# A change to a kernel

A Trainium2 kernel in raw Bass. Each change is traced through the code before it is run; then its result is given, and at the end why.

## The inputs

From the reference program:

~~~python
D_MODEL = 1024
BATCH = 1
SEQ = 128
DEPTH = 1
DEC_BATCH = 1
DEC_SEQ = 512
PAST_LEN = 128
GRID_W = 64
RMS_EPS = 1e-6
DN_HEADS = 8
DN_DK = 128
DN_DV = 128
DN_WK = DN_HEADS * DN_DK
DN_WV = DN_HEADS * DN_DV
DN_CONV = 3
DN_CHUNK = 64
NA_HEADS = 8
NA_HD = 64
NA_W = NA_HEADS * NA_HD
NA_KR = 8
NA_KC = 16
NA_QCB = 16
NA_SLAB = 32
NA_NCB = GRID_W // NA_QCB
FFN_HIDDEN = -(-8 * D_MODEL // (3 * 256)) * 256
OFF_Z = 2 * DN_WK + DN_WV
OFF_BETA = OFF_Z + DN_WV
OFF_A = OFF_BETA + 2 * DN_HEADS
OFF_NA = OFF_A + 2 * DN_HEADS
OFF_GATE = OFF_NA + 3 * NA_W
N_IN = OFF_GATE + 2 * D_MODEL
kernel_name = 'hybrid_deltanet_natten_dit_step'
_drawn_inputs = setup_inputs
def setup_inputs(seed: int = 0) -> dict:
    key = jax.random.key(seed)
    ks = jax.random.split(key, 26)
    f32 = jnp.float32
    D = D_MODEL
    def nrm(k, shape, s):
        return jax.random.normal(k, shape, f32) * s
    dt = jnp.exp(jax.random.uniform(ks[13], (DEPTH, 2, DN_HEADS), f32, math.log(1e-3), math.log(1e-1)))
    return {
        'x_prompt': nrm(ks[0], (BATCH, SEQ, D), 1.0),
        'x_sample': nrm(ks[1], (DEC_BATCH, DEC_SEQ, D), 1.0),
        'c': nrm(ks[2], (DEC_BATCH, D), 1.0),
        'cache_na_k': nrm(ks[3], (DEC_BATCH, DEPTH, PAST_LEN, NA_HEADS, NA_HD), 1.0),
        'cache_na_v': nrm(ks[4], (DEC_BATCH, DEPTH, PAST_LEN, NA_HEADS, NA_HD), 1.0),
        'state_dn': nrm(ks[5], (DEC_BATCH, DEPTH, 2, DN_HEADS, DN_DK, DN_DV), DN_DK ** -0.5),
        'c_ctx': nrm(ks[6], (D,), 1.0),
        'w_ada': nrm(ks[7], (DEPTH, D, 6 * D), 0.5 * D ** -0.5),
        'b_ada': nrm(ks[8], (DEPTH, 6 * D), 0.02),
        'norm1_g': 1.0 + nrm(ks[9], (DEPTH, D), 0.02),
        'w_in': nrm(ks[10], (DEPTH, D, N_IN), D ** -0.5),
        'dn_conv': nrm(ks[11], (DEPTH, DN_CONV, 2 * DN_WK + DN_WV), DN_CONV ** -0.5),
        'dn_a_log': jnp.log(jax.random.uniform(ks[12], (DEPTH, 2, DN_HEADS), f32, 1.0, 16.0)),
        'dn_dt_bias': dt + jnp.log(-jnp.expm1(-dt)),
        'dn_norm_g': 1.0 + nrm(ks[14], (DEPTH, DN_DV), 0.02),
        'w_pa': nrm(ks[15], (DEPTH, DN_WV, D), DN_WV ** -0.5),
        'na_qnorm_g': 1.0 + nrm(ks[16], (DEPTH, NA_HD), 0.02),
        'na_knorm_g': 1.0 + nrm(ks[17], (DEPTH, NA_HD), 0.02),
        'na_rpb': nrm(ks[18], (DEPTH, NA_HEADS, 2 * NA_KR - 1, 2 * NA_KC - 1), 0.1),
        'w_pb': nrm(ks[19], (DEPTH, NA_W, D), NA_W ** -0.5),
        'w_out': nrm(ks[20], (DEPTH, D, D), D ** -0.5),
        'norm2_g': 1.0 + nrm(ks[21], (DEPTH, D), 0.02),
        'ffn_w1': nrm(ks[22], (DEPTH, D, FFN_HIDDEN), D ** -0.5),
        'ffn_w3': nrm(ks[23], (DEPTH, D, FFN_HIDDEN), D ** -0.5),
        'ffn_w2': nrm(ks[24], (DEPTH, FFN_HIDDEN, D), FFN_HIDDEN ** -0.5),
    }
def setup_inputs(seed=0):
    import zlib
    import numpy as np
    out = dict(_drawn_inputs(seed))
    spreads = {}
    factors = {'cache_na_k': 5.32,
     'cache_na_v': 3.913,
     'state_dn': 6.653,
     'dn_norm_g': 26.873,
     'na_qnorm_g': 8.0,
     'na_knorm_g': 8.21,
     'na_rpb': 64.0,
     'norm2_g': 8.0}
    for name, (base, spread) in spreads.items():
        noise = np.random.default_rng([zlib.crc32(name.encode()), seed]).standard_normal(out[name].shape)
        drawn = base * np.exp(spread * noise) if base else spread * noise
        out[name] = jnp.asarray(drawn.astype(out[name].dtype))
    for name, factor in factors.items():
        out[name] = (out[name] * factor).astype(out[name].dtype)
    return out
~~~

## The kernel

This version passes the check below. Parts that the changes do not touch are left out, as marked.

~~~python
from contextlib import ExitStack
import numpy as np
import concourse.bass as bass
from concourse import mybir
F32 = mybir.dt.float32
F32R = mybir.dt.float32r
ACT = mybir.ActivationFunctionType
ALU = mybir.AluOpType
AX = mybir.AxisListType
ds = bass.ds
P = 128
D = 1024
KD = D // P
CTX, LAT = 128, 512
TOK = LAT + CTX
NT = TOK // P
CT = LAT // P
EPS = 1e-6
H, DK = 8, 128
U = 2 * NT
# ... lines 21 to 23 left out
NA_H, NA_D = 8, 64
# ... lines 25 to 29 left out
GRID_W, ROWS = 64, 8
KR, KC = 8, 16
RPB = (2 * KR - 1) * (2 * KC - 1)
NEG = -1e30
NG, EG, NEG_EG, EK, GL, BETA = range(6)
NPRM = 6
LEVELS = (16,)
LE, GE, GT, LT, ID, ONE = range(6)
NSQ = 6
PAIRS = GT
def shape_constants():
# ... lines 41 to 53 left out
    for cb in range(GRID_W // KC):
        q = cb * KC + np.arange(P)[:, None] % KC
        key = (cb - 1) * KC + np.arange(3 * KC)[None]
        first = np.clip(q - KC // 2, 0, GRID_W - KC)
        window[:, cb] = np.where((key >= first) & (key < first + KC), 0.0, NEG)
    return squares.reshape(P, -1), levels.reshape(P, -1), window.reshape(P, -1)
class Steps:
    def __init__(self, sem, names):
        self.sem, self.names, self.at = sem, names, {n: i + 1 for i, n in enumerate(names)}
        assert len(self.at) == len(names), names
        self.n, self.next, self.owed = len(names), 0, 0
    def done(self, ins, name):
        assert self.names[self.next % self.n] == name, (self.names[self.next % self.n], name)
        ins.then_inc(self.sem, 1 + self.owed)
        self.next, self.owed = self.next + 1, 0
    def pass_to(self, name):
        while self.names[self.next % self.n] != name:
            self.next, self.owed = self.next + 1, self.owed + 1
# ... lines 72 to 79 left out
    def value(self, turn, name):
        return (turn + 1) * self.n + self.at[name]
    def after(self, name):
        return self.at[name]
def wait_apart(e, passed, *waits):
    values = [value if isinstance(value, int) else e.to_reg(value) for _, value in waits]
    e.wait_ge(passed, 1)
# ... lines 87 to 93 stand in the diff
    for s in range(NT):
        if s:
            names += [f"ks {s} {d}" for d in "fb"]
        names += [f"y {s} {d}" for d in "fb"]
# ... lines 98 to 104 stand in the diff
            names += [f"qs {s} {d}" for d in "fb"]
        names += [f"v {s} {d}" for d in "fb"]
        names += ["hi 6"] + [f"state {d}" for d in "fb"] if not s else []
    return names + ["silu q", "silu k", "square", "silu z", "silu v", "o square", "o norm", "norm"]
NE, NE_LAST = 3, 7
# ... lines 110 to 114 left out
STRIPS = {"first": (0, "k", 1, "v", "z", 2), "mid": ("q", 0, "k", 1, "v", "z", 2), "last": (0, 1, 2, 3, 4, 5, "z", 6)}
# ... lines 116 to 122 left out
def dve_steps():
# ... lines 124 to 131 stand in the diff
        names += [f"conv {n}" for n in CONV_AT[s][0]]
        names += ["lo 6"] if s == NT - 1 else []
        names += [f"S {s} {d}" for d in "fb"] if 0 < s < NT - 1 else []
# ... lines 135 to 138 left out
UNITS = [(p, hh, c) for p in range(KP) for c in range(NT) for hh in range(2)]
G = len(UNITS)
PAIRS_OF_HEADS = G // 2
def key_tiles(c):
    if c == CT:
        return [], 3 * P, (3 * P, 4 * P)
    first, last = max(c - 1, 0), min(c + 1, CT - 1)
    at = P if last - first == 1 else 0
# ... lines 147 to 249 left out
def act_ff_steps():
    names = ["up 0 0", "A21 1", "up 0 1", "A22 1", "A11 1", "A12 1", "A11 2", "A21 2", "silu 0", "T1", "T2", "A12 2", "A22 2", "T3", "T4"]
    names += ["silu 1", "A11 3", "S1 3", "S2 3", "silu 2", "A12 3", "S3 3", "S4 3", "A22 3"]
    late = ["B11 2", "D1 2"]
    for n in range(FIRST, LAST + 1):
        kind, what = TURNS[n]
        if kind == "up":
# ... lines 257 to 264 left out
            else:
                names += [f"D2 {n}", f"S3 {n + 1}", f"B21 {n}", f"D3 {n}", f"B22 {n}", f"S4 {n + 1}", f"A22 {n + 1}", f"D4 {n}"]
                late = []
# ... lines 268 to 276 left out
def dve_ff_steps():
    names = ["up 0 0", "A21 1", "up 0 1", "A22 1", "A11 1", "A12 1", "t gate", "t up", "A11 2", "A21 2", "sum T1", "sum T3", "sum T2", "sum T4"]
    names += ["hid 0", "A12 2", "A22 2", "T1", "T2", "hid 1", "A11 3", "T3", "S1 3", "S2 3", "hid 2", "A12 3", "S3 3", "T4", "S4 3", "A22 3", "sum D1 2"]
    soon, late = [], ["B11 2", "D1 2"]
    for n in range(FIRST, LAST + 1):
        more = [f"{o} {n + 1}" for o in OPERANDS] if n < LAST else []
        w = dict(zip(OPERANDS, more))
        if TURNS[n][0] == "up":
# ... lines 285 to 288 left out
            if even(n):
                names += [w["S2"], f"hid {n}", f"sum D1 {n}", *AT_HIDDEN.get(n, ()), w["S3"], w["S4"], w["A22"]]
                soon, late = [], [f"B11 {n}", f"D1 {n}"]
            elif TURNS[n + 1][0] == "up":
                names += [f"sum D2 {n}", f"sum D3 {n}", w["S2"], f"hid {n}", f"D2 {n}", f"sum D4 {n}", w["S3"], w["S4"], w["A22"]]
                soon, late = [f"D3 {n}", f"B22 {n}"], [f"B21 {n}", f"D4 {n}"]
            else:
                names += [f"sum D2 {n}", f"sum D3 {n}", f"hid {n}"]
                soon, late = [], []
# ... lines 298 to 305 left out
        for done, o in second if TURNS[n][1][1] == 1 else usual:
# ... lines 307 to 315 left out
def build(nc, A):
    top = ExitStack()
    with top:
        def sb(name, shape, stack=top, dtype=F32):
            return stack.enter_context(nc.sbuf_tensor(name, shape, dtype))
        def sem(name):
            return top.enter_context(nc.semaphore(name))
# ... lines 323 to 326 left out
        sq_c = sb("sq_c", [P, NSQ, P])
        lv_c = sb("lv_c", [P, 2 * len(LEVELS) + 2, 32])
        cols = sb("cols", [P, 160])
# ... lines 330 to 339 left out
        ps = top.enter_context(nc.psum_tensor("ps", [P, 8, 512], F32))
# ... lines 341 to 346 left out
        IDN = sq_c[:, ID, :]
# ... lines 348 to 353 left out
        PAIR = 2 * P
# ... lines 355 to 383 left out
        mods_mm = sem("mods_mm")
# ... lines 385 to 391 stand in the diff
        ba_turned = sem("ba_turned")
        ba_act = sem("ba_act")
        ba_dve = sem("ba_dve")
# ... lines 395 to 401 stand in the diff
        prm_done = sem("prm_done")
# ... lines 403 to 405 left out
        raw = {k: sem(f"raw_{k}") for k in "qkv"}
        ld_e = sem("ld_e")
        strip_e = sem("strip_e")
# ... lines 409 to 414 stand in the diff
        st_S = sem("st_S")
        slot = {"q": 0, "k": 1, "v": 2, "z": 3}
        pe_dn = Steps(sem("pe_dn"), pe_steps())
        act_dn = Steps(sem("act_dn"), act_steps())
        dve_dn = Steps(sem("dve_dn"), dve_steps())
# ... lines 420 to 482 left out
        rpb_rows_dram = nc.dram_tensor("rpb_rows_dram", (KC, NA_H * (2 * KR - 1) * 3 * KC), F32)
# ... lines 484 to 489 left out
        WH = [WAH_r[:, (2 + i) * D:(3 + i) * D].rearrange("p (k c) -> p k c", k=KD) for i in range(2)]
# ... lines 491 to 496 left out
        rows = sb("rows", [P, 2, P], start)
# ... lines 498 to 501 left out
        alog = sb("alog", [P, 2 * H], start)
        dtb = sb("dtb", [P, 2 * H], start)
# ... lines 504 to 509 left out
        diag = rstd[:, :].rearrange("p (t c) -> p t c", t=NT)
# ... lines 511 to 514 left out
        gcr = xinf[0:40, 3840:3840 + TOK]
# ... lines 516 to 518 left out
        dn = work.enter_context(ExitStack())
# ... lines 520 to 528 stand in the diff
        Sc = sb("Sc", [P, 2, P], dn)
        rv = sb("rv", [P, 4, P], dn)
# ... lines 531 to 536 stand in the diff
        Pc, Pc_r = sb_rounded("Pc", [P, U, 32], dn)
        taps = sb("taps", [P, 3, 3], dn)
        nrm = sb("nrm", [P, 2, NT], dn)
# ... lines 540 to 547 left out
        L32, Lown = Pc, Yc[:, :, 0:16]
# ... lines 549 to 558 left out
        conv = sb("conv", [P, 3, TOK + 4], dn)
        msk = sb("msk", [P, 2, P], dn)
        X64 = sb("X64", [P, NT, 64], dn)
        XT = sb("XT", [P, U, P], dn)
# ... lines 563 to 577 left out
        GQ, GK = 140, 141
# ... lines 579 to 622 left out
        late = top.enter_context(ExitStack())
# ... lines 624 to 661 left out
        def blocks_of(flat, at, n=KD // 2):
# ... lines 663 to 720 left out
        def wide(w):
# ... lines 722 to 728 left out
        def typed(t, lo=0, n=NT):
            return t.rearrange("p (d t) c -> p d t c", d=2)[:, :, lo:lo + n, :]
        @block.sync
        def _(e):
            squares_in = A["squares"].rearrange("p (a b) -> p a b", b=P)
            e.dma_start(sq_c[:, ID:ONE + 1, :], squares_in[:, ID:ONE + 1, :]).then_inc(ld_const, 16)
            for t in range(NT):
                src = A["x_sample"][0, t * P:(t + 1) * P, :] if t < CT else A["x_prompt"][0]
# ... lines 737 to 745 left out
            def ada_in(i):
                for j in range(2):
                    for kind in range(2):
                        src = w_ada[:, 4 * j:4 * j + 4, kind * D + i * PAIR:kind * D + (i + 1) * PAIR]
                        e.dma_start(WP[i][:, 4 * j:4 * j + 4, kind * PAIR:(kind + 1) * PAIR], src).then_inc(ld_wp[i][j], 16)
# ... lines 751 to 757 left out
            e.dma_start(wba[:, :, :], w_in[:, :, OFF_BETA:OFF_BETA + 4 * H]).then_inc(ld_wba, 16)
# ... lines 759 to 770 stand in the diff
            def decay_rows(h):
                e.dma_start(GCB[:, :, :], gc_dram.rearrange("(d h) c -> h d c", d=2)[ds(h, 1), :, :].rearrange("o d c -> (o d) c").partition_broadcast(P)).then_inc(ld_gc, 16)
# ... lines 773 to 775 left out
            def extra_in(h, j):
                e.wait_ge(strip_e, h * NE + (j + 1))
                e.dma_start(WE, w_in[:, :, ds(OFF_NA + EXT[h * NE + j] * P, P)]).then_inc(ld_e, 16)
            def extra_store(h, j):
                e.wait_ge(e_out, h * NE + (j + 2))
# ... lines 781 to 793 left out
            def ada_second(h):
                e.wait_ge(pe_dn.sem, pe_dn.value(h, "ada half"))
                e.dma_start(WA, w_ada[:, :, ds((18 + h * 4) * P, 2 * P)]).then_inc(ld_wa[1], 16)
            def rows_out(h):
                e.wait_ge(act_dn.sem, act_dn.value(h, "ada rows"))
                for j in range(4):
                    e.dma_start(heads_rows[32 * j + 2 * h:32 * j + 2 * h + 2, :], arow[32 * j:32 * j + 2, :]).then_inc(rows_kept, 16)
            def states_out(h):
# ... lines 802 to 807 stand in the diff
                else:
                    e.wait_ge(strip["q"], h + 2)
                    e.dma_start(LASTW[0], w_in[:, :, ds(OFF_NA + EXT[(h + 1) * NE] * P, P)]).then_inc(ld_w["q"], 16)
                extra_in(h, 1)
                extra_store(h, 0)
# ... lines 813 to 818 stand in the diff
                if strips_after_next:
# ... lines 820 to 824 left out
                else:
                    e.wait_ge(strip_e, (h + 1) * NE + 1)
                    e.dma_start(LASTW[1], w_in[:, :, ds(OFF_NA + EXT[(h + 1) * NE + 1] * P, P)]).then_inc(ld_e, 16)
# ... lines 828 to 830 left out
                strip_in(kind, 1)
# ... lines 832 to 839 stand in the diff
            e.dma_start(rpb_dram[0:1, 32 + NA_H * RPB:], zrow[:, :]).then_inc(rpb_pad, 16)
            e.dma_start(rpb_dram[0:1, 32:32 + NA_H * RPB], A["na_rpb"][0].rearrange("h a b -> (h a b)").unsqueeze(0)).then_inc(rpb_pad, 16)
            e.wait_ge(cum_mm, 1)
            e.dma_start(sq_c[:, PAIRS, :], A["squares"][:, NSQ * P:(NSQ + 1) * P]).then_inc(ld_pairs, 16)
# ... lines 844 to 849 left out
            for r in range(ROWS):
                src = rpb_rows_dram[:, :].rearrange("c (h x) -> c h x", h=NA_H)[:, :, (KR - 1 - r) * 3 * KC:(KR - 1 - r + ROWS) * 3 * KC]
# ... lines 852 to 855 left out
            last = H - 1
# ... lines 857 to 873 left out
            def bias_in(p, hh):
                e.dma_start(bias[:, hh, :, :].rearrange("p r x -> p (r x)"), rpb_table_dram[:, 2 * p + hh, :]).then_inc(ld_bias[hh], 16)
# ... lines 876 to 878 left out
            extra_store(last, 0)
            last_strip(1)
# ... lines 881 to 886 stand in the diff
                e.dma_start(f0[:, j, :], ext_dram[KP * j:KP * j + 1, :, :].rearrange("o p c -> p (o c)")).then_inc(ld_f0, 16)
            extra_store(last, 2)
# ... lines 889 to 895 left out
            e.wait_ge(pe_dn.sem, pe_dn.value(last, "Y6"))
            e.wait_ge(dve_dn.sem, dve_dn.value(last, "Y6"))
# ... lines 898 to 912 left out
            e.wait_ge(pool_dn.sem, pool_dn.value(last, "A"))
# ... lines 914 to 984 left out
            def wait(steps, name):
                e.wait_ge(steps.sem, steps.after(name))
# ... lines 987 to 1034 left out
        def _(e):
# ... lines 1036 to 1114 left out
            first, second = range(0, KD // 2), range(KD // 2, KD)
# ... lines 1116 to 1168 left out
            for d, t in ((0, CT), (1, CT), *((d, t) for d in range(2) for t in range(CT))):
                dst = ps[:, (5, 7)[d], t * P:(t + 1) * P] if t < CT else ps[:, 6, (2 + d) * P:(3 + d) * P]
# ... lines 1171 to 1174 left out
            for d in range(2):
                for t in range(NT):
                    dst = ps[32 * d:32 * d + H, t // CT, (t % CT) * P:(t % CT + 1) * P]
# ... lines 1178 to 1193 left out
            for k in range(KD):
# ... lines 1195 to 1202 left out
                    pe_dn.done(m, "norm")
# ... lines 1204 to 1210 stand in the diff
                    e.wait_ge(steps.sem, steps.value(turn, name))
                fill = [(kind, k) for kind in STRIPS[part][:-2] for k in range(KD)]
# ... lines 1213 to 1235 left out
                def sums_free(kind):
                    if kind == "z" and more:
                        e.wait_ge(raw["v"], h + 2)
                    elif kind == "z":
                        e.wait_ge(e_out, h * NE + NE_LAST)
                    elif kind == order[0]:
                        if part == "first":
                            e.wait_ge(gc_out, 1)
# ... lines 1244 to 1251 stand in the diff
                def taken_out(of):
                    if isinstance(of, str):
                        e.wait_ge(raw[of], h + 2)
                    else:
                        e.wait_ge(e_out, h * NE + (of + 2))
                def filler(queue, n):
                    for _ in range(min(n, len(queue))):
                        kind, k = queue.pop(0)
                        if k == 0:
                            sums_free(kind)
                        strip_mm(kind, k)
                gaps = ("P4", "turn P4", "Y4", "turn Y4", "P5", "turn P5", "Y5", "turn Y5", "P6", "Y6", "scan", "first")
                before = dict(zip(gaps, {
                    "first": (12, 0, 3, 1, 1, 1, 1, 0, 2, 1, 1, 1),
                    "mid": (12, 2, 2, 2, 2, 2, 2, 1, 3, 2, 1, 1),
# ... lines 1267 to 1286 stand in the diff
                        m = e.matmul(ps[g:g + 32, 5, r:r + P], one[:, u, :], other[:, u, :], start=True, stop=True, skip_group_check=True)
                    pe_dn.done(m, f"{name} wide")
# ... lines 1289 to 1292 left out
                for n in (4, 5):
                    filler(fill, before[f"P{n}"])
                    wait(dve_dn, f"X{n - 1}")
                    wait(act_dn, "L diag" if n < 5 else "L pairs")
                    if n == 4:
# ... lines 1298 to 1304 stand in the diff
                    turn_wide(f"P{n}")
                    filler(fill, before[f"Y{n}"])
                    wait(dve_dn, f"XT{n - 1}")
                    if n < 5:
                        wait(dve_dn, f"P{n}")
                    else:
                        wait(act_dn, "P5")
# ... lines 1312 to 1319 left out
                wait_apart(e, vec_out, (act_dn.sem, act_dn.value(h, "Y5")), (dve_dn.sem, dve_dn.value(h, "Y5")))
                for u in (t + d * NT for t in range(NT) for d in range(2)):
                    lo, hi, d = (0, 64, 0) if u < NT else (64, 0, 1)
# ... lines 1323 to 1326 left out
                wait_apart(e, vec_out, (act_dn.sem, act_dn.value(h, "P6")), (dve_dn.sem, dve_dn.value(h, "P6")))
                for u in (t + d * NT for t in range(NT) for d in range(2)):
                    lo, hi, d = (0, 64, 0) if u < NT else (64, 0, 1)
# ... lines 1330 to 1337 left out
                for s in range(NT):
                    tile = ((CT, CT), (0, 3), (1, 2), (2, 1), (3, 0))[s]
                    if s:
                        for d in range(2):
                            if s > 1:
                                wait(dve_dn, f"S {s - 1} {'fb'[d]}")
                            for w in range(2):
                                m = e.matmul(ps[:, 2 + d, w * P:(w + 1) * P], kq[:, tile[d], w, :], S[:, d, :], start=True, stop=True, skip_group_check=True)
                            pe_dn.done(m, f"ks {s} {'fb'[d]}")
                        filler(zfill, 1)
                    for d in range(2):
# ... lines 1349 to 1355 stand in the diff
                        u = d * NT + tile[d]
                        wait(act_dn, f"v {s} {'fb'[d]}")
                        if s:
                            wait(dve_dn, f"o {s - 1} {'fb'[d]}")
                        if s == 1:
                            wait(act_dn, f"state {'fb'[d]}")
# ... lines 1362 to 1366 left out
                def turn_o():
                    wait(act_dn, "silu z")
                    wait(dve_dn, "o normed")
                    for t in range(NT):
                        dst = ps[:, 0, t * P:(t + 1) * P] if t < CT else ps[:, 1, 0:P]
# ... lines 1372 to 1409 left out
            def wait(steps, name):
                e.wait_ge(steps.sem, steps.after(name))
# ... lines 1412 to 1717 left out
        def _(e):
# ... lines 1719 to 1769 left out
            ada_out_row(3)
# ... lines 1771 to 1777 stand in the diff
            e.wait_ge(ba_mm, 1)
# ... lines 1779 to 1785 left out
            e.activation(sp[:, 2, :, :], sp[:, 1, :, :], ACT.Exp, scale=-1.0).then_inc(ba_act, 1)
# ... lines 1787 to 1789 left out
            def silu(kind, turn):
# ... lines 1791 to 1810 left out
            def decay(turn):
# ... lines 1812 to 1820 left out
            for n in range(6):
                kind, d = (EG, EG, EK, EK, GL, GL)[n], n % 2
                src = ps[:, 4, n * 40:(n + 1) * 40].rearrange("p (t h) -> p t h", h=H)
# ... lines 1824 to 1850 left out
                e.wait_ge(pe_dn.sem, pe_dn.value(h - 1, "kq"))
                e.wait_ge(pool_dn.sem, pool_dn.value(h - 1, "A"))
# ... lines 1853 to 1865 left out
            def head(h, part):
                more = part != "last"
                def wait(steps, name, turn=h):
                    e.wait_ge(steps.sem, steps.value(turn, name))
                def big(at):
# ... lines 1871 to 1875 left out
                    src = raw_of(part, kind) if kind is not None else W[:, slot["q"], :, :]
                    dst = big_of(part, kind, first_of(h)) if kind is not None else WH[first_of(h + 1)]
# ... lines 1878 to 1892 left out
                big("2")
# ... lines 1894 to 1909 stand in the diff
                    wait(pe_dn, f"{name} wide")
# ... lines 1911 to 1922 left out
                wait(pe_dn, "ada half")
                e.wait_ge(rows_kept, h * 4 * 16)
                act_dn.done(e.activation(arow[:, 0:2 * P], ps[:, 4, 0:2 * P], ACT.Copy), "ada half")
                if part != "first":
                    strip_out(1)
                wide_out("Y4", "Y4")
# ... lines 1929 to 1934 stand in the diff
                strip_out(2)
                wide_out("Y5", "Y5 wide")
                wait(pe_dn, "Y5")
                act_dn.done(e.activation(Yc[:, :, :], ps[:, 6, 0:U * 32].rearrange("p (u c) -> p u c", u=U), ACT.Copy), "Y5")
                wait(pe_dn, "ada rows")
                act_dn.done(e.activation(arow[:, 2 * P:4 * P], ps[:, 4, 0:2 * P], ACT.Copy), "ada rows")
                big("5")
                wait(pe_dn, "P6")
# ... lines 1943 to 1998 left out
                if not more:
# ... lines 2000 to 2003 left out
                    of_heads = ps[:, 7, 272:272 + 8 * H].rearrange("p (s h c) -> p h s c", s=4, c=2)
# ... lines 2005 to 2011 stand in the diff
# ... lines 2012 to 2018 left out
# ... lines 2019 to 2025 stand in the diff
                    e.wait_ge(pe_na.sem, pe_na.after("sums c 0"))
                    act_na.done(e.activation(ss0[:, :, LAT:TOK], both_kinds(4), ACT.Ln, bias=epsc[:, 0:1], scale=1.0 / NA_D), "ln 0")
# ... lines 2028 to 2058 left out
            e.wait_ge(pool_dn.sem, pool_dn.value(H - 1, "A"))
            e.wait_ge(st_S, 16 * 2 * H + 32)
            pa_hi_of(1)
            def wait(steps, name):
                e.wait_ge(steps.sem, steps.after(name))
# ... lines 2064 to 2144 left out
            def wait(steps, name):
                e.wait_ge(steps.sem, steps.after(name))
# ... lines 2147 to 2320 left out
        def _(e):
# ... lines 2322 to 2391 left out
            exact_h(7)
# ... lines 2393 to 2399 stand in the diff
            e.memset(raws[:, :, 2 + TOK:4 + TOK], 0.0).then_inc(zero_done, 1)
            def taps_of(h):
                ctap = cols[:, CONV:CONV + 72].rearrange("p (t j h) -> p t j h", t=3, j=3)
                dve_dn.done(e.tensor_copy(taps[:, :, :], ctap[:, :, :, ds(h, 1)].rearrange("p t j o -> p t (j o)")), "taps")
# ... lines 2404 to 2409 left out
                    e.wait_ge(dve_dn.sem, dve_dn.value(turn, "taps"))
# ... lines 2411 to 2419 left out
                dve_dn.done(e.tensor_copy(prm[:, :, :], params[:, ds(h, 1), :, :].rearrange("p o k u -> p (o k) u")), "prm")
# ... lines 2421 to 2432 left out
            taps_of(0)
# ... lines 2434 to 2440 stand in the diff
            e.tensor_tensor(sp[:, 0, :, :], logits[:, :, 2 * H:4 * H], dtb[:, :].unsqueeze(1).to_broadcast([P, NT, 2 * H]), ALU.add).then_inc(ba_dve, 1)
# ... lines 2442 to 2446 left out
            e.tensor_tensor(sp[:, 2, :, :], sp[:, 3, :, :], sp[:, 1, :, :], ALU.add).then_inc(ba_dve, 1)
# ... lines 2448 to 2462 left out
            for u in range(U):
# ... lines 2464 to 2466 left out
                src = ps[:, (5, 7)[d], t * P:(t + 1) * P] if t < CT else ps[:, 6, (2 + d) * P:(3 + d) * P]
# ... lines 2468 to 2474 left out
            e.tensor_scalar(params[:, :, BETA, :], params[:, :, BETA, :], 1.0, None, ALU.add).then_inc(prm_done, 1)
# ... lines 2476 to 2478 left out
            dve_dn.pass_to("prm")
            prm_of(0)
# ... lines 2481 to 2487 stand in the diff
            def head(h, part):
                more = part != "last"
                def wait(steps, name, turn=h):
                    e.wait_ge(steps.sem, steps.value(turn, name))
                def done(m, name):
                    dve_dn.done(m, name)
# ... lines 2494 to 2545 left out
                done(e.tensor_tensor(Xc[:, :, :].rearrange("p u (b c) -> p u b c", b=2), X16.rearrange("p (u c) -> p u c", u=U).unsqueeze(2).to_broadcast([P, U, 2, 16]), own16, ALU.mult), "X3")
                def turn_x(n):
                    wait(dve_dn, f"X{n}")
                    for q in range(4):
# ... lines 2550 to 2555 stand in the diff
                small("3")
                wait(pe_dn, "Y4")
                done(e.tensor_tensor(Xc[:, :, :], Xc[:, :, :], ps[:, 6, 0:U * 32].rearrange("p (u c) -> p u c", u=U), ALU.add), "X4")
# ... lines 2559 to 2561 left out
                e.tensor_copy(X64[32:64, 0:NT, 32:64], Xc[32:64, 0:NT, :])
                e.tensor_copy(X64[64:96, 0:NT, 0:32], Xc[64:96, NT:U, :])
                done(e.tensor_copy(X64[96:128, 0:NT, 32:64], Xc[96:128, NT:U, :]), "X64")
# ... lines 2565 to 2570 stand in the diff
                e.transpose(XT[0:32, 0:NT, 32:64], Yc[32:64, 0:NT, :])
                e.transpose(XT[64:96, 0:NT, 96:128], Yc[96:128, 0:NT, :])
                e.transpose(XT[32:64, NT:U, 0:32], Yc[0:32, NT:U, :])
                done(e.transpose(XT[96:128, NT:U, 64:96], Yc[64:96, NT:U, :]), "XT64")
                small("5")
                wait(pe_dn, "P6")
                done(e.tensor_copy(P6c[0:64, 0:NT, :], ps[0:64, 6, 0:NT * 64].rearrange("p (u c) -> p u c", u=NT)), "P6")
                small("z")
                wait(pe_dn, "Y6")
                done(e.tensor_copy(XT[64:128, NT:U, 0:64], ps[64:128, 3, 0:NT * 64].rearrange("p (u c) -> p u c", u=NT)), "Y6")
                if more:
                    taps_of(h + 1)
# ... lines 2583 to 2589 stand in the diff
                            conv_piece(name, h)
                        else:
                            dve_dn.leave_out(f"conv {name}")
                if not more:
                    dve_dn.leave_out("taps")
                for s in range(NT):
                    tile = ((CT, CT), (0, 3), (1, 2), (2, 1), (3, 0))[s]
                    if s:
# ... lines 2598 to 2605 stand in the diff
                    for d in range(2):
                        u = d * NT + tile[d]
                        if 0 < s < NT - 1:
                            wait(pe_dn, f"av {s} {'fb'[d]}")
                            if s > 1:
                                wait(dve_dn, f"S {s - 1} {'fb'[d]}")
                            else:
                                e.wait_ge(ld_S, 32 * (h + 1))
                            done(e.scalar_tensor_tensor(S[:, d, :], S[:, d, :], prm[:, GL, u:u + 1], ps[:, (5, 7)[d], P:2 * P], ALU.mult, ALU.add), f"S {s} {'fb'[d]}")
# ... lines 2615 to 2657 left out
            def wait(steps, name):
                e.wait_ge(steps.sem, steps.after(name))
# ... lines 2660 to 2701 left out
            def minimum(g):
                p, hh, c = UNITS[g]
# ... lines 2704 to 2709 left out
                add = bm[:, hh, c if c < CT else 0, lo:hi]
# ... lines 2711 to 2801 left out
            def wait(steps, name):
                e.wait_ge(steps.sem, steps.after(name))
# ... lines 2804 to 3099 left out
                def wait(steps, name, turn=h):
                    e.wait_ge(steps.sem, steps.value(turn, name))
# ... lines 3102 to 3105 left out
                pool_dn.done(e.tensor_tensor(typed(AT[:, :, :]), kqs[:, :, 1, :].unsqueeze(1).to_broadcast([P, 2, NT, P]), typed(dtm[:, :, :]), ALU.mult), "A")
# ... lines 3107 to 3115 left out
            e.wait_ge(pe_dn.sem, pe_dn.value(H - 1, "Y6"))
            e.wait_ge(dve_dn.sem, dve_dn.value(H - 1, "Y6"))
# ... lines 3118 to 3137 left out
            def wait(steps, name):
                e.wait_ge(steps.sem, steps.after(name))
# ... lines 3140 to 3165 left out
def kernel(**inputs):
# ... lines 3167 to 3171 left out
    A = {n: nc.dram_tensor("in_" + n, a.shape, mybir.dt.from_np(a.dtype), kind="ExternalInput").ap() for n, a in arrays.items()}
    for name, shape in _OUTS:
        A[name] = nc.dram_tensor("out_" + name, shape, F32, kind="ExternalOutput").ap()
# ... lines 3175 to 3177 left out
~~~

## The check

Each version is built for the chip and then run in the instruction-level simulator with its race detector on. The run must end, and the outputs must be finite and agree with the reference within bounds. A version can fail by a data race, a semaphore race, a deadlock, NaN or inf, wrong values, a read of memory that it has not written, or a refusal by the build. The simulator fills memory that was never written with NaN and refuses most reads of bytes that still belong to an earlier tile.

## Change 1, to the kernel above

~~~diff
--- before.py
+++ after.py
@@ -87,7 +87,7 @@
     for (sem, _), value in zip(waits, values):
         e.wait_ge(sem, value)
 def pe_steps():
-    names = ["turn k v"]
+    names = []
     for n in (4, 5):
         names += [f"P{n} wide"] + (["ada half"] if n == 4 else []) + [f"P{n}", f"Y{n} wide"] + (["ada rows"] if n == 5 else []) + [f"Y{n}"]
     names += ["P6", "Y6"]
@@ -98,7 +98,7 @@
         names += [f"av {s} {d}" for d in "fb"]
     return names + ["norm", "kq", "turn o"]
 def act_steps():
-    names = ["kq", "L32", "L diag", "hi 1", "hi 2", "L pairs", "kd", "v rows", "hi 2 late", "P4", "hi 3", "ada half", "Y4", "hi 4", "P5 wide", "P5", "Y5 wide", "Y5", "ada rows", "hi 5", "P6", "hi z", "decay", "Y6"]
+    names = ["kq", "L32", "L diag", "hi 1", "hi 2", "L pairs", "hi 2 late", "P4", "hi 3", "ada half", "Y4", "hi 4", "kd", "P5 wide", "P5", "Y5 wide", "Y5", "ada rows", "hi 5", "P6", "hi z", "decay", "Y6"]
     for s in range(NT):
         names += ["hi 7"] if s == NT - 1 else []
         if s:
@@ -124,8 +124,8 @@
     names = ["L", "L32", "X one", "L32 turned", "L own", "L16", "L16 turned"] + [f"row {t}" for t in range(15)] + ["lo 1"]
     for t in range(15):
         names += [f"term {t}", f"lane {t}"] + {6: ["lo 2"], 9: ["lo 2 late"]}.get(t, [])
-    names += ["X3", "XT3", "P4", "lo 3", "X4", "XT4", "lo 4"]
-    names += ["X64", "XT diag", "Y5", "XT64", "lo 5", "P6", "lo z", "Y6", "taps"]
+    names += ["X3", "XT3", "k turned", "v turned", "P4", "lo 3", "X4", "XT4", "lo 4"]
+    names += ["X64", "XT diag", "v rows", "Y5", "XT64", "lo 5", "P6", "lo z", "Y6", "taps"]
     for s in range(NT):
         if s:
             names += [f"r {s} {d}" for d in "fb"]
@@ -385,7 +385,7 @@
         mods_out = sem("mods_out")
         ada_out = sem("ada_out")
         gain_done = sem("gain_done")
-        ld_ba = sem("ld_ba")
+        ld_mid = sem("ld_mid")
         ld_wba = sem("ld_wba")
         ba_mm = sem("ba_mm")
         ba_T = sem("ba_T")
@@ -395,7 +395,7 @@
         cum_mm = sem("cum_mm")
         gc_mm = sem("gc_mm")
         gc_out = sem("gc_out")
-        st_gc = sem("st_gc")
+        st_mid = sem("st_mid")
         ld_gc = sem("ld_gc")
         dt_sub = sem("dt_sub")
         dt_first = sem("dt_first")
@@ -409,6 +409,7 @@
         e_out = sem("e_out")
         st_e = sem("st_e")
         gc_dram = nc.dram_tensor("gc_dram", (2 * H, TOK), F32)
+        kv_dram = [nc.dram_tensor(f"{w}_dram", (4, P // 4, 4, TOK // 4), F32) for w in "kv"]
         x_dram = nc.dram_tensor("x_dram", (P, KD, TOK), F32)
         ext_dram = nc.dram_tensor("ext_dram", (NE * (H - 1) + NE_LAST, P, TOK), F32)
         ld_S = sem("ld_S")
@@ -520,9 +521,11 @@
         kq = sb("kq", [P, NT, 2, P], dn)
         zs = sb("zs", [P, TOK], dn)
         sqkq = sb("sqkq", [P, NT, 2, P], dn)
-        sb("under_vrow", [P, 2 * 136 * U - 120 * U], dn)
+        kT = sb("kT", [P, TOK], dn)
+        sb("under_vrow", [P, 2 * 136 * U - 120 * U - TOK], dn)
         all_rows = sb("all_rows", [P, 120 * U], dn)[:, :]
-        vrow = sb("vrow", [P, NT, P], dn)
+        vrow = sb("vrow", [P, TOK], dn)
+        by_quarter = [t.rearrange("p (q t c) -> p q t c", q=4, t=NT) for t in (kT[:, :], vrow[:, :])]
         kd = sb("kd", [P, U, P], dn)
         gm = sb("gm", [P, U, P], dn)
         dt = sb("dt", [P, U, P], dn)
@@ -531,6 +534,7 @@
         rr, vn = rv[:, 0:2, :], rv[:, 2:4, :]
         tq = sb("tq", [P, 2, P], dn)
         ob = sb("ob", [P, 2, NT, P], dn)
+        turned = [ob[:, w, :, :].rearrange("p t c -> p (t c)") for w in range(2)]
         prm = sb("prm", [P, NPRM, U], dn)
         GCB = sb("GCB", [P, 2, TOK], dn)
         Xc = sb("Xc", [P, U, 32], dn)
@@ -759,12 +763,12 @@
             ada_in(2)
             ada_in(3)
             opening_in("v")
-            e.dma_start(sq_c[:, 0:ID, :], squares_in[:, 0:ID, :]).then_inc(ld_ba, 16)
-            e.dma_start(alog[:, :], A["dn_a_log"].rearrange("o d h -> o (d h)").partition_broadcast(P)).then_inc(ld_ba, 16)
-            e.dma_start(dtb[:, :], A["dn_dt_bias"].rearrange("o d h -> o (d h)").partition_broadcast(P)).then_inc(ld_ba, 16)
+            e.dma_start(sq_c[:, 0:ID, :], squares_in[:, 0:ID, :]).then_inc(ld_mid, 16)
+            e.dma_start(alog[:, :], A["dn_a_log"].rearrange("o d h -> o (d h)").partition_broadcast(P)).then_inc(ld_mid, 16)
+            e.dma_start(dtb[:, :], A["dn_dt_bias"].rearrange("o d h -> o (d h)").partition_broadcast(P)).then_inc(ld_mid, 16)
             for j, name in enumerate(("na_qnorm_g", "na_knorm_g")):
                 for hh in range(2):
-                    e.dma_start(cols[NA_D * hh:NA_D * (hh + 1), GQ + j:GQ + j + 1], A[name].rearrange("o d -> d o")).then_inc(ld_ba, 16)
+                    e.dma_start(cols[NA_D * hh:NA_D * (hh + 1), GQ + j:GQ + j + 1], A[name].rearrange("o d -> d o")).then_inc(ld_mid, 16)
             e.dma_start(WE, w_in[:, :, OFF_NA:OFF_NA + P]).then_inc(ld_e, 16)
             e.wait_ge(x_out, 2 * NT)
             e.dma_start(x_dram[:, :, :], xs[:, :, :]).then_inc(st_x, 16)
@@ -802,6 +806,14 @@
                 for d in range(2):
                     e.wait_ge(act_dn.sem, act_dn.value(h, f"state {'fb'[d]}"))
                     e.dma_start(A["new_state"][0, 0, d, ds(h, 1), :, :].rearrange("o k v -> k (o v)"), Sc[:, d, :]).then_inc(st_S, 16)
+            def turns(h):
+                for w in range(2):
+                    e.wait_ge(dve_dn.sem, dve_dn.value(h, f"{'kv'[w]} turned"))
+                    for a in range(4):
+                        e.dma_start(kv_dram[w][a, :, :, :].rearrange("j q x -> q j x"), turned[w][:, a * (TOK // 4):(a + 1) * (TOK // 4)]).then_inc(st_mid, 16)
+                e.wait_ge(st_mid, 32 + 128 * (h + 1))
+                for w in range(2):
+                    e.dma_start((kT, vrow)[w][:, :], kv_dram[w][:, :, :, :].rearrange("a j q x -> (a j) (q x)")).then_inc(ld_mid, 16)
             def head(h, strips_after_next):
                 if strips_after_next:
                     strip_in("q", h + 2)
@@ -813,6 +825,7 @@
                 ada_second(h)
                 if strips_after_next:
                     strip_in("k", h + 2)
+                turns(h)
                 extra_in(h, 2)
                 extra_store(h, 1)
                 rows_out(h)
@@ -832,8 +845,8 @@
             e.wait_ge(ada_sel, 4)
             e.wait_ge(gc_out, 1)
             for d in range(2):
-                e.dma_start(gc_dram[d * H:(d + 1) * H, :], gcr[32 * d:32 * d + H, :]).then_inc(st_gc, 16)
-            e.wait_ge(st_gc, 32)
+                e.dma_start(gc_dram[d * H:(d + 1) * H, :], gcr[32 * d:32 * d + H, :]).then_inc(st_mid, 16)
+            e.wait_ge(st_mid, 32)
             opening(0, True)
             e.wait_ge(zrow_done, 1)
             e.dma_start(rpb_dram[0:1, 0:32], zrow[:, :]).then_inc(rpb_pad, 16)
@@ -881,6 +894,7 @@
             last_in(4, ld_e)
             extra_store(last, 1)
             ada_second(last)
+            turns(last)
             last_strip(2)
             e.wait_ge(st_e, 16 * (max(EXT.index(KP * j) for j in range(3)) + 1) + 16)
             for j in range(3):
@@ -1204,7 +1218,7 @@
                 if k == 4:
                     e.wait_ge(act_dn.sem, act_dn.value(-1, "norm"))
                     products(0)
-                    pe_dn.pass_to("turn k v")
+                    pe_dn.pass_to("P4 wide")
             def head(h, part):
                 more = part != "last"
                 def wait(steps, name, turn=h):
@@ -1244,8 +1258,10 @@
                     elif kind == order[1]:
                         wait(act_dn, "kq")
                     elif kind == order[2]:
-                        wait(act_dn, "kd")
-                        wait(act_dn, "v rows")
+                        if part == "first":
+                            e.wait_ge(raw["q"], 2)
+                        else:
+                            e.wait_ge(e_out, h * NE + 1)
                     else:
                         i = order.index(kind)
                         taken_out(order[0] if i == 3 else order[i - 1])
@@ -1267,20 +1283,7 @@
                     "last": (12, 2, 2, 2, 2, 2, 2, 2, 3, 3, 4, 4)}[part]))
                 assert KD + sum(before.values()) == len(fill)
                 wait(dve_dn, "o out", h - 1)
-                filler(fill, 2)
-                if part == "first":
-                    e.wait_ge(raw["q"], 2)
-                else:
-                    e.wait_ge(e_out, h * NE + 1)
-                wait(act_dn, "silu v", h - 1)
-                for w in range(2):
-                    for t in range(NT):
-                        at = 1 + t * P + (t == CT)
-                        src = kq[:, t, 0, :] if w == 0 else conv[:, 2, at:at + P]
-                        dst = ps[:, 2 + w, t * P:(t + 1) * P] if t < CT else ps[:, 4, w * P:(w + 1) * P]
-                        m = e.transpose(dst, src, IDN)
-                pe_dn.done(m, "turn k v")
-                filler(fill, KD - 2)
+                filler(fill, KD)
                 def wide(name, one, other):
                     for u in range(U):
                         g, r = 32 * (u % 4), u // 4 * P
@@ -1298,7 +1301,6 @@
                         taken_out(order[1])
                     wide(f"P{n}", Xc, LNTd if n < 5 else LNTp)
                     if n == 4:
-                        wait(act_dn, "kd")
                         pe_dn.done(ada_rows(4, 2 * P, WA, ld_wa[0:1], h * 16 + 16), "ada half")
                     filler(fill, before[f"turn P{n}"])
                     wait(act_dn, f"P{n}" if n < 5 else "P5 wide")
@@ -1349,7 +1351,10 @@
                         u = d * NT + tile[d]
                         if s:
                             wait(dve_dn, f"r {s} {'fb'[d]}")
-                        m = e.matmul(ps[:, (4, 6)[d], 0:P], XT[:, u, :], rr[:, d, :] if s else vrow[:, CT, :], start=True, stop=True)
+                        if s:
+                            m = e.matmul(ps[:, (4, 6)[d], 0:P], XT[:, u, :], rr[:, d, :], start=True, stop=True)
+                        else:
+                            m = e.matmul(ps[:, (4, 6)[d], 0:P].rearrange("p (q c) -> p q c", q=4), XT[:, u, :], by_quarter[1][:, :, CT, :], start=True, stop=True)
                         pe_dn.done(m, f"y {s} {'fb'[d]}")
                     filler(zfill if s else fill, 1 if s else before["first"])
                     for d in range(2):
@@ -1771,7 +1776,7 @@
             opening_big(OPENING_BIG["v"], W[:, slot["v"], :, :], ld_w["v"], 16)
             round_h(6)
             round_h(7)
-            e.wait_ge(ld_ba, 16 * 7)
+            e.wait_ge(ld_mid, 16 * 7)
             e.activation(alog[:, :], alog[:, :], ACT.Exp).then_inc(ba_act, 1)
             e.wait_ge(zero_done, 3)
             raw_out("q", 1)
@@ -1894,16 +1899,6 @@
                 for p, c, u in ((0, 32, 0), (64, 96, 0), (32, 0, NT), (96, 64, NT)):
                     m = e.activation(LNTp[p:p + 32, u:u + NT, c:c + 32], LNT[p:p + 32, u:u + NT, c:c + 32], ACT.Copy)
                 act_dn.done(m, "L pairs")
-                wait(pe_dn, "turn k v")
-                for u in range(U):
-                    t = u % NT
-                    src = ps[:, 2, t * P:(t + 1) * P] if t < CT else ps[:, 4, 0:P]
-                    m = e.activation(kd[:, u, :], src, ACT.Copy, scale=prm[:, EK, u:u + 1])
-                act_dn.done(m, "kd")
-                for t in range(NT):
-                    src = ps[:, 3, t * P:(t + 1) * P] if t < CT else ps[:, 4, P:2 * P]
-                    m = e.activation(vrow[:, t, :], src, ACT.Copy, scale=nrm[:, 0, t:t + 1])
-                act_dn.done(m, "v rows")
                 if more:
                     e.preload_act_table_set("exp_and_others")
                 def wide_out(name, done):
@@ -1929,6 +1924,10 @@
                 if part == "first":
                     strip_out(1)
                 big("4")
+                e.wait_ge(ld_mid, 16 * 7 + 32 * h + 32)
+                for u in range(U):
+                    m = e.activation(kd[:, u, :].rearrange("p (q c) -> p q c", q=4), by_quarter[0][:, :, u % NT, :], ACT.Copy, scale=prm[:, EK, u:u + 1])
+                act_dn.done(m, "kd")
                 wide_out("P5", "P5 wide")
                 wait(pe_dn, "P5")
                 act_dn.done(e.activation(Pc[:, :, :], ps[:, 6, 0:U * 32].rearrange("p (u c) -> p u c", u=U), ACT.Copy), "P5")
@@ -2005,7 +2004,6 @@
                     e.activation(mods[:, 16:48, :].rearrange("p (h s) c -> p h s c", s=4), of_heads, ACT.Copy).then_inc(mods_out, 1)
                     act_dn.pass_to("o square")
                 if more:
-                    wait(pe_dn, "turn k v")
                     silu("v", h)
                 wait(dve_dn, "o scaled")
                 for t in range(NT):
@@ -2019,7 +2017,7 @@
                 else:
                     act_dn.pass_to("kq")
                     e.preload_act_table_set("natural_log_exp_and_others")
-                    wait(pe_dn, "turn k v")
+                    wait(dve_dn, "v turned")
                     e.wait_ge(pe_na.sem, pe_na.after("sums k 0"))
                     act_na.done(e.activation(ss0[:, 1, 0:LAT], ps[:, 6, :], ACT.Ln, bias=epsc[:, 0:1], scale=1.0 / NA_D), "ln k 0")
                     e.activation(ss0[:, 0, 0:LAT], ps[:, 5, :], ACT.Ln, bias=epsc[:, 0:1], scale=1.0 / NA_D)
@@ -2393,7 +2391,7 @@
             small_h(6)
             small_h(7)
             opening_kind("v", 4)
-            e.wait_ge(ld_ba, 16 * 7)
+            e.wait_ge(ld_mid, 16 * 7)
             e.tensor_scalar(msk[:, :, :], sq_c[:, LE:GE + 1, :], 1.0, -NEG, ALU.subtract, ALU.mult).then_inc(zero_done, 1)
             e.memset(raws[:, :, 0:1], 0.0)
             e.memset(raws[:, :, 1 + LAT:2 + LAT], 0.0)
@@ -2434,7 +2432,7 @@
             for name in ("q0", "q1", "q"):
                 dve_dn.pass_to(f"conv {name}")
                 conv_piece(name, -1)
-            e.wait_ge(ld_ba, 16 * 7)
+            e.wait_ge(ld_mid, 16 * 7)
             e.tensor_scalar(cols[:, GQ:GQ + 1], cols[:, GQ:GQ + 1], float(NA_D) ** -0.5, None, ALU.mult).then_inc(gain_q, 1)
             e.wait_ge(ba_turned, 1)
             logits = ps[:, 6, 64:64 + NT * 32].rearrange("p (t c) -> p t c", t=NT)
@@ -2481,7 +2479,7 @@
             dve_dn.pass_to("1/norm")
             row_scales(-1)
             e.wait_ge(zrow_done, 2)
-            e.wait_ge(st_gc, 32)
+            e.wait_ge(st_mid, 32)
             dve_dn.pass_to("L")
             dve_dn.settle(e)
             opening_small(WE_r, WE, WH[0], 6)
@@ -2550,6 +2548,11 @@
                         m = e.transpose(XTd[q * 32:q * 32 + 32, :, q * 32:q * 32 + 32], Xc[q * 32:q * 32 + 32, :, :])
                     done(m, f"XT{n}")
                 turn_x(3)
+                wait(act_dn, "silu v", h - 1)
+                to_k, to_v = (t.rearrange("p (a t c) -> p t a c", a=4, t=NT) for t in turned)
+                done(e.transpose(to_k, kq[:, :, 0, :].rearrange("p t (a c) -> p t a c", a=4)), "k turned")
+                e.transpose(to_v[:, 0:CT, :, :], conv[:, 2, 1:1 + LAT].rearrange("p (t a c) -> p t a c", t=CT, a=4))
+                done(e.transpose(to_v[:, CT, :, :], conv[:, 2, 2 + LAT:2 + TOK].rearrange("p (a c) -> p a c", a=4)), "v turned")
                 wait(pe_dn, "P4")
                 mask = lv_c[:, 0:2, :].unsqueeze(2).to_broadcast([P, 2, NT, 32])
                 done(e.tensor_tensor(typed(Pc[:, :, :]), ps[:, 6, 0:U * 32].rearrange("p (d t c) -> p d t c", d=2, t=NT), mask, ALU.mult), "P4")
@@ -2565,6 +2568,9 @@
                 for q in range(4):
                     m = e.transpose(XT[q * 32:q * 32 + 32, :, q * 32:q * 32 + 32], Xc[q * 32:q * 32 + 32, :, :])
                 done(m, "XT diag")
+                e.wait_ge(ld_mid, 16 * 7 + 32 * h + 32)
+                vb = nrm[:, 0, :].unsqueeze(1).unsqueeze(3).to_broadcast([P, 4, NT, P // 4])
+                done(e.tensor_tensor(by_quarter[1], by_quarter[1], vb, ALU.mult), "v rows")
                 wait(act_dn, "Y5")
                 e.tensor_copy(X64[32:64, 0:NT, 0:32], Yc[32:64, 0:NT, :])
                 done(e.tensor_copy(X64[64:96, 0:NT, 32:64], Yc[64:96, NT:U, :]), "Y5")
@@ -2583,7 +2589,7 @@
                 def conv_next(s, after):
                     for name in CONV_AT[s][after]:
                         if more and name == "v0":
-                            wait(pe_dn, "turn k v")
+                            wait(dve_dn, "v turned")
                         elif more and name[1:] == "0":
                             wait(act_dn, f"silu {name[0]}", h - 1)
                         if more:
@@ -2598,8 +2604,9 @@
                         for d in range(2):
                             u = d * NT + tile[d]
                             wait(pe_dn, f"ks {s} {'fb'[d]}")
-                            wait(act_dn, "v rows")
-                            done(e.scalar_tensor_tensor(rr[:, d, :], ps[:, 2 + d, 0:P], prm[:, NEG_EG, u:u + 1], vrow[:, tile[d], :], ALU.mult, ALU.add), f"r {s} {'fb'[d]}")
+                            wait(dve_dn, "v rows")
+                            r, below = (t.rearrange("p (q c) -> p q c", q=4) for t in (rr[:, d, :], ps[:, 2 + d, 0:P]))
+                            done(e.scalar_tensor_tensor(r, below, prm[:, NEG_EG, u:u + 1], by_quarter[1][:, :, tile[d], :], ALU.mult, ALU.add), f"r {s} {'fb'[d]}")
                     conv_next(s, 0)
                     if s == NT - 1:
                         small("6")
~~~

### Trace

1. Hunks in order.
- `pe_steps` loses "turn k v"; `act_steps` loses "v rows" and moves "kd" after "hi 4"; `dve_steps` gains "k turned", "v turned", "v rows".
- `ld_ba`→`ld_mid`, `st_gc`→`st_mid`; both get new increments.
- New DRAM `kv_dram` (4,32,4,160) twice; new `kT` [P,640] cut from `under_vrow`; `vrow` flat [P,640]; views `by_quarter`; `turned` aliases `ob`.
- Sync: `turns(h)`: 8 stores `ob`→DRAM on `st_mid`, 2 loads →`kT`,`vrow` on `ld_mid`; called in `head` and for `last`.
- PE: `pass_to("P4 wide")`; `sums_free` for `order[2]` changed; transposes into banks 2,3,4 removed; `wait(act_dn,"kd")` before "ada half" removed; "y 0" reads `by_quarter[1]`.
- ACT: old `kd`/`vrow` copies removed; new `kd` from `kT`; wait before `silu("v")` removed; last head waits "v turned".
- DVE: three transposes into `ob`; in-place scale of `vrow`; "v0" and "r" waits moved to `dve_dn`.

2. Space and names. `under_vrow` was 2·136·10−1200 = 1520 columns, now 880; `kT` takes 640; total unchanged. Step names are unique and emitted in listed order: DVE X3, XT3, k turned, v turned, P4; X64, XT diag, v rows, Y5; ACT "hi 4" (`big("4")`), kd, "P5 wide". PE's first name is now "P4 wide", matching `pass_to`. `filler(fill, 2)` + `KD-2` = `KD`, so the assert holds.

3. Layout. The DVE transpose works per 32×32 block (the Trainium skill, "VectorE: DVE Perf Modes"). `kq[32q+i, t, 0, 32a+j]` lands at partition 32q+j, column a·160+t·32+i. The store for `a` reads columns a·160..+160 over 128 partitions into `"j q x -> q j x"`: partition 32q+j pairs with `dram[a,j,q,x]`. The load `"(a j) (q x)"` gives partition 32a+j, column q·160+t·32+i, i.e. token 32a+j of tile t, channel 32q+i. `by_quarter[...][:, :, t, :]` yields (q,c) = channel order. For v: tiles 0–3 from columns 1..513, context tile from 514..642, equal to the old `at = 1 + t*P + (t == CT)` = 514; `conv` has 644 columns. The mapping is right. `vb` broadcasts `nrm[:,0,t]` over q and c, as the old per-tile scale did. All DVE operands are SBUF from partition 0.

4. `st_mid`. 32 from the gc stores; head h adds 8·16 = 128. Waits: h=0 160, h=3 544, h=7 1056, each the full total issued. DVE's `wait_ge(st_mid, 32)` precedes "L" of head 0, while the first new store needs "k turned", later on DVE. Only the gc stores can meet it.

5. `ld_mid`. 7 loads = 112; the three 112 waits come before DVE/ACT enter head 0, and the new loads need "v turned". Head waits: h=0 144, h=1 176, h=7 368; full totals. Could head h+1's loads fill head h's count? They need "k turned" h+1, after DVE's own wait in head h; for ACT, DVE waits `act_dn "Y5"` in head h, which follows ACT's wait and "kd". Unambiguous.

6. Are `kT`/`vrow` overwritten early? Loads of h+1 follow "v turned" h+1. `kT` reader "kd" h is closed by DVE's `wait(act_dn, "Y5")`. `vrow` readers: DVE "r s" h complete on the same FIFO before "k turned" h+1 increments; PE "y 0" h precedes "ks 1", which DVE waits. `kv_dram` rewrite in h+1 follows DVE's `ld_mid` wait in h. Closed. `kT` and the shortened `under_vrow` lie in the region whose name suggests an alias beneath `vrow`; any such view other than `gcr` is in left-out lines. The `all_rows` and `vrow` offsets are unchanged.

7. PE reading `vrow` and `kd`. The printed "y" loop for s=0 has no wait. PE earlier waits `dve_dn "P6"` h via `wait_apart`, and "P6" follows "v rows" in `dve_steps`: closed. PE waits `act_dn "P5 wide"`, after "kd", before any "av". ACT rewriting `kd` in h: it waits `pe_dn "ada half"` h, after PE's h−1 "av" matmuls, which complete in order (the Trainium skill, "PSUM — Partial Sum Buffer").

8. `ob` as staging. DVE's later "o s" writes follow its `ld_mid` wait, which follows Sync's `st_mid` total, so the stores have read `ob`. Conversely, are head h−1's readers of `ob` done at "k turned" h? ACT's "o square", "o norm" come after "silu v" in `act_steps`, so the new `wait(act_dn, "silu v", h-1)` does not cover them; DVE "X3" depends on ACT "L32" of h by name, later than them. PE `turn_o` of h−1 is followed by DVE's "o out" h−1 evacuation, before head h on DVE. The lines stating these waits and `turn_o`'s source are left out.

9. `kq` read at "k turned": writers precede PE "kq" h−1, consumed before "L" h. The rewrite for h+1 is "silu k" itself in the tail of head h, behind DVE's "r"/"o" chain. The writer lines are left out.

10. Removed wait before `silu("v", h)`: is `conv[:,2]` rewritten before "v turned" reads it? DVE's conv "v0" waits `dve_dn "v turned"`. ACT reaches "silu v" after "v 4", "silu z", and after "P5 wide" waits on PE, which waited `dve_dn "X4"`, later than "v turned". Closed transitively.

11. Removed PE waits. `wait(act_dn,"kd")` before "ada half" guarded bank 4 columns 0..128 against the old "kd" copies, which no longer read PSUM. Remaining bank-4 users from h−1: ACT "ada half", "ada rows" and "v s" reading y; PE waits `act_dn "L diag"` of h first. The strips: for "mid", `order` = q,0,k,1,v,…; `order[2]` previously waited "kd"/"v rows" because banks 2,3 held the transposes. The transposes themselves waited `e_out ≥ h*NE+1` (or `raw["q"] ≥ 2` in "first"), the evacuation of those banks' previous strip; that wait now stands on `order[2]`, consistent. DVE/ACT reads of banks 2,3 from h−1's scan precede "o out" h−1, waited at head start. In "last", `e_out ≥ 22` matches the old value 7·3+1.

12. Deadlock? `turns(h)` blocks Sync until "v turned" h. Before it, `ada_second` waits PE "ada half", `strip_in("k")` waits a strip release. DVE's turns need only X3, XT3 and ACT h−1. PE then needs ACT "P5 wide", hence "kd", hence the loads. Does PE need, before that, anything Sync issues after `turns`? `extra_in(h,2)` feeds strip 2, last in `STRIPS`, outside `fill`. ACT's `rows_kept ≥ 64h` comes from `rows_out(h-1)`. Does `strip_in("k", h+2)` wait on ACT after "kd"? In "mid", fillers before P5: 8+12+2+2+2+2+2 = 30 of order q,0,k,1, so k's matmuls (17–24) are issued before; `big`/`small` steps "hi 3","hi 4" precede "kd". In "last", `last_in(4)` and `extra_store(last,1)` precede `turns`; `e_out ≥ 24` needs `strip_out(0)`, which comes before "P4" and "kd". The bodies of `strip_in` and `last_in` are left out.

13. Legality. The "y 0" matmul writes a contiguous [4,32] PSUM view, 128 fp32, with a strided moving operand whose steps (160, 1) stay inside the row. DMA runs are 640 B; partitions come from dim 0 of the SBUF side. Whether a DVE transpose takes three free dims, the Trainium skill does not say; each innermost block is 32 wide on 128 partitions.

14. Weighing. No printed line yields a certain fault: layout, counts and step orders agree. Residual risks, ranked: a race on `ob` against h−1's readers, a Sync-side deadlock through left-out waits, a build refusal of the 4-D transpose. The riskiest new access is the reload of `vrow`/`kT`, closed by `e.wait_ge(st_mid, 32 + 128 * (h + 1))` and the `ld_mid` totals. The forecast is a pass.

Verdict before the run: it passes the check (chance of passing: 62 in 100).

### Result

The version passed the check. It also gave the right result on a Trainium2 chip.

## Why change 1 passed

A near version failed with a semaphore race:

~~~text
SemaphoreRace: SP (I-149) waits for semaphore $153 st_mid >= 96, which can be met by SP (I-139) (incremented it to 48), SP (I-140) (incremented it to 64), SP (I-141) (incremented it to 80), SP (I-142) (incremented it to 96) and also by SP (I-144) (incremented it to 112), SP (I-145) (incremented it to 128), SP (I-146) (incremented it to 144), SP (I-147) (incremented it to 160): on hardware the wait may pass after either.
~~~

From that version to this one:

~~~diff
--- before.py
+++ after.py
@@ -812,6 +812,6 @@
                     for a in range(4):
                         e.dma_start(kv_dram[w][a, :, :, :].rearrange("j q x -> q j x"), turned[w][:, a * (TOK // 4):(a + 1) * (TOK // 4)]).then_inc(st_mid, 16)
+                e.wait_ge(st_mid, 32 + 128 * (h + 1))
                 for w in range(2):
-                    e.wait_ge(st_mid, 32 + 128 * h + 64 * (w + 1))
                     e.dma_start((kT, vrow)[w][:, :], kv_dram[w][:, :, :, :].rearrange("a j q x -> (a j) (q x)")).then_inc(ld_mid, 16)
             def head(h, strips_after_next):
@@ -1925,5 +1925,5 @@
                     strip_out(1)
                 big("4")
-                e.wait_ge(ld_mid, 16 * 7 + 32 * h + 16)
+                e.wait_ge(ld_mid, 16 * 7 + 32 * h + 32)
                 for u in range(U):
                     m = e.activation(kd[:, u, :].rearrange("p (q c) -> p q c", q=4), by_quarter[0][:, :, u % NT, :], ACT.Copy, scale=prm[:, EK, u:u + 1])
~~~

The weakest place was the round trip through `kv_dram` in `turns(h)`. Eight stores, four for k and four for v, add 16 each to one semaphore, `st_mid`, and Sync issues all eight before it waits.

The rule is in the Trainium skill, "DMA: Bandwidth & Descriptors": DMAs from one engine need not complete in issue order, and with several in flight on one semaphore a partial count can be filled by the later ones. Only the full total proves that all landed. `e.wait_ge(st_mid, 32 + 128 * (h + 1))` is that total: 160 for h=0, 1056 for h=7.

The near version waited `32 + 128 * h + 64 * (w + 1)`, which is 96 for h=0, w=0. The message shows that wait, I-149, met by I-139 to I-142 (48 to 96) or by I-144 to I-147 (112 to 160), likely the k and the v stores. The load of `kT` could then read stale `k_dram` bytes. Message and skill page agree.

The second hunk applies the same rule to `ld_mid`: ACT waited for 128 with two loads in flight and now waits for 144. The message does not name that wait; the first hunk repaired alone is not run. The chip run confirms the layout.

The trace in hindsight. Step 4 decided it: 160, 544 and 1056 recount as full totals of `st_mid`; step 5's 144, 176, 368 also hold.

Step 3's mapping holds: in `kq` the partition is the channel, so DRAM index `q` is the channel quarter and `a` the token quarter, which gives token 32a+j, channel 32q+i. Its "All DVE operands are SBUF" is false for the changed "r" step, whose `below` is a view of `ps`, in PSUM. Step 13's "DMA runs are 640 B" is true of the stores alone: the loads' rows `(q x)` are 640 contiguous fp32, 2,560 B.

Steps 6, 8, 9, 11 and 12 rested on left-out lines. The run settles the `ob` race, the Sync deadlock and the build's acceptance of the three-free-dim transpose.

To carry over. When a change puts several DMAs in flight on one semaphore, as in a store-then-reload through DRAM, compute each wait value and check that every increment it does not count is ordered after the wait or after the increments it counts.
